# A change to a kernel

A Trainium2 kernel in raw Bass. Each change is traced through the code before it is run; then its result is given, and at the end why.

## The inputs

From the reference program:

~~~python
D_MODEL = 1024
BATCH = 1
SEQ = 256
DEPTH = 2
N_MIXERS = 2
N_RWKV = (DEPTH + N_MIXERS - 1) // N_MIXERS
N_NSA = DEPTH // N_MIXERS
N_VRES = N_RWKV - 1
NORM_EPS = 1e-6
MLP_HIDDEN = 4 * D_MODEL
RWKV_HEAD_DIM = 64
RWKV_HEADS = D_MODEL // RWKV_HEAD_DIM
RWKV_GN_EPS = 64e-5
LORA_DECAY = max(32, int(round(1.8 * D_MODEL ** 0.5 / 32)) * 32)
LORA_ICLR = max(32, int(round(1.8 * D_MODEL ** 0.5 / 32)) * 32)
LORA_VRES = max(32, int(round(1.3 * D_MODEL ** 0.5 / 32)) * 32)
LORA_GATE = max(32, int(round(0.6 * D_MODEL ** 0.8 / 32)) * 32)
NSA_HEAD_DIM = 64
NSA_HEADS = D_MODEL // NSA_HEAD_DIM
NSA_KV_HEADS = NSA_HEADS // 4
NSA_GROUP = NSA_HEADS // NSA_KV_HEADS
CMP_BLOCK = 32
CMP_STRIDE = 16
CMP_HIDDEN = 2 * NSA_HEAD_DIM
SLC_BLOCK = 64
N_SELECT = 16
WINDOW = 512
Q_BLOCK = 64
SEL_BIG = 1e9
NSA_Q_COLS = NSA_HEADS * NSA_HEAD_DIM
NSA_KV_COLS = NSA_KV_HEADS * NSA_HEAD_DIM
NSA_IN_COLS = NSA_Q_COLS + 6 * NSA_KV_COLS + 3 * NSA_HEADS
~~~

The reference program's inputs, by name, type and shape:

~~~text
x: float32 [1, 256, 1024]
mix_norm: float32 [2, 1024]
mlp_norm: float32 [2, 1024]
mlp_w1: float32 [2, 1024, 4096]
mlp_w2: float32 [2, 4096, 1024]
rwkv_mu: float32 [1, 6, 1024]
rwkv_w_in: float32 [1, 1024, 3072]
rwkv_w0: float32 [1, 1024]
rwkv_w1: float32 [1, 1024, 64]
rwkv_w2: float32 [1, 64, 1024]
rwkv_a0: float32 [1, 1024]
rwkv_a1: float32 [1, 1024, 64]
rwkv_a2: float32 [1, 64, 1024]
rwkv_v0: float32 [0, 1024]
rwkv_v1: float32 [0, 1024, 32]
rwkv_v2: float32 [0, 32, 1024]
rwkv_g1: float32 [1, 1024, 160]
rwkv_g2: float32 [1, 160, 1024]
rwkv_k_k: float32 [1, 1024]
rwkv_k_a: float32 [1, 1024]
rwkv_r_k: float32 [1, 16, 64]
rwkv_ln_w: float32 [1, 1024]
rwkv_ln_b: float32 [1, 1024]
rwkv_w_out: float32 [1, 1024, 1024]
nsa_w_in: float32 [1, 1024, 2608]
nsa_cmp_pe: float32 [1, 2, 32, 64]
nsa_cmp_w1: float32 [1, 2, 2048, 128]
nsa_cmp_w2: float32 [1, 2, 128, 64]
nsa_q_norm: float32 [1, 64]
nsa_k_norm: float32 [1, 3, 64]
nsa_w_out: float32 [1, 1024, 1024]
~~~

## The kernel

This version passes the check below. Parts that the changes do not touch are left out, as marked.

~~~python
import math
from contextlib import ExitStack
import concourse.bass as bass
import numpy as np
from concourse import mybir
P = 128
D = 1024
T = 256
FT = D // P
TT = T // P
HID = 4 * D
HT = HID // P
HD = 64
H = D // HD
C = 64
NCH = T // C
SUB = 16
LD, LI, LG = 64, 64, 160
HKV = 4
GRP = H // HKV
CB, CS = 32, 16
NB = T // CS - 1
NQ, NKV = D, HKV * HD
# ... lines 24 to 26 left out
GELU_A, GELU_B = 2 * math.sqrt(2 / math.pi), 0.044715
FAR = 1e30
FLOOR = -1e25
SLOPES = [2.0 ** (-8.0 * (h + 1) / H) for h in range(H)]
UE = 1024
RING = 4
GW = 256
# ... lines 34 to 59 left out
    adc = np.empty((P, TT, H, 16))
# ... lines 61 to 69 left out
    at, off = {}, 0
# ... lines 71 to 83 left out
def rwkv_nsa_trunk(nc, t, out):
# ... lines 85 to 87 left out
    AXX = mybir.AxisListType.X
# ... lines 89 to 91 left out
    def place(name, shape, off=None, dt=f32):
        size = 4 * int(np.prod(shape[1:]))
        if off is None:
            off = base[0]
            base[0] = (off + size + 63) // 64 * 64
        return nc.alloc_sbuf_tensor_at(name, shape, dt, offset=off)
    h = place("h", [P, FT, T])
    raw = place("raw", [P, RING, UE])
    whi = place("whi", [P, RING, UE], dt=r32)
    wlo = place("wlo", [P, RING, UE], dt=r32)
    kept = CONST_AT["unit"][0]
    cst = place("cst", [P, kept])
    par = place("par", [P, 144])
    tiny = place("tiny", [P, 8])
    roots = base[0]
    rs = place("rs", [P, T + TT])
    ri = place("ri", [P, T + TT])
    BLK = 4 * FT * T
    blk = base[0]
    off = lambda n, b=0: blk + n * BLK + b
    misc = blk + 16 * BLK
    A0, B0 = 12, 14
    xh = [place(f"xh{n}", [P, FT, T], off(12 + 2 * n), r32) for n in range(2)]
    xl = [place(f"xl{n}", [P, FT, T], off(13 + 2 * n), r32) for n in range(2)]
# ... lines 116 to 155 left out
    INV = {"L": 1, "sq1": 2, "sq2": 3, "add2": 4, "sq3": 5, "add3": 6, "add4": 7, "m32a": 8, "m32b": 9,
           "m64a": 10, "m64b": 11}
    NINV, NDVE, NACT, NPOOL = 11, 13, 5, 2
# ... lines 159 to 177 left out
    cw1 = place("cw1", [P, 2, CB // 2, P], off(9))
    cw2 = place("cw2", [P, 2, 2, HD], off(14))
    gw = place("gw", [P, FT, NG], off(14, 1024))
    perow = place("perow", [2 * CB, 2, HD], off(14, 2560))
    pec = place("pec", [P, 2 * CB], off(14, 3072))
    Qn = place("Qn", [P, FT, T], off(1))
    kv = place("kv", [P, 4, 2, T], off(2))
# ... lines 185 to 199 stand in the diff
    PcT = place("PcT", [P, TT, HKV, P], off(8, 4096))
    csm = place("csm", [P, 4, TT, H], off(7, 4096))
    SB = [place(f"SB{n}", [P, 4, T], o) for n, o in enumerate([off(0), off(0, 4096), off(11), off(11, 4096)])]
    PT = place("PT", [P, 2, 4, TT, P], off(5))
    qss = place("qss", [P, FT, T], off(0))
# ... lines 205 to 208 left out
    ps = ctx.enter_context(nc.psum_tensor("ps", [P, 8, 512], f32))
    def cc(name, p0=0, p1=P):
        o, w = CONST_AT[name]
        return cst[p0:p1, o:o + w]
    names = ["mix0", "mix1", "mlp0", "mlp1", "mu0", "mu1", "mu2", "mu3", "mu4", "mu5", "w0", "a0",
             "k_k", "k_a", "r_k", "ln_w", "ln_b"]
    pcol = {n: FT * i for i, n in enumerate(names)}
    for i, n in enumerate(["qn", "kn0", "kn1", "kn2"]):
        pcol[n] = FT * len(names) + i
    NPAR = FT * len(names) + 4
    def pv(name, k=0):
        return par[:, pcol[name] + k:pcol[name] + k + 1]
    def kview(w):
        return w.rearrange("(k p) n -> p k n", p=P)
    w_in, w_o = kview(t["rwkv_w_in"][0]), kview(t["rwkv_w_out"][0])
# ... lines 224 to 230 stand in the diff
        U0[name] = n
# ... lines 232 to 238 stand in the diff
        G0[name], EV0[name] = n, ev[who]
        n += cnt
        ev[who] += cnt
    XH0 = {x: 4 * i for i, x in enumerate(["r", "k", "v", "a", "nsa", "b"])}
    XL0 = {"r": ("xl_dve", 0, 4), "k": ("xl_dve", 4, 4), "v": ("xl_dve", 8, 4), "a": ("xl_dve", 12, 8),
# ... lines 244 to 250 stand in the diff
            sems[name] = ctx.enter_context(nc.semaphore(name))
        return sems[name]
    with ctx:
        raw_in = [sem(f"raw_in{s}") for s in range(RING)]
        hi_ready = sem("hi_ready")
        lo_ready = sem("lo_ready")
        unit_used = sem("unit_used")
        ev_act = sem("ev_act")
        ev_dve = sem("ev_dve")
        block = ctx.enter_context(nc.Block())
        @block.sync
        def _(sp):
# ... lines 263 to 265 left out
            sp.dma_start(par[:, 0:NPAR], t["par"]).then_inc(sem("par_in"), 16)
            def load(u, src):
                s = u % RING if isinstance(u, int) else None
                dst = raw[:, s, :].rearrange("p (k n) -> p k n", n=GW)
                if u >= RING:
                    sp.wait_ge(lo_ready, u - RING + 1)
                sp.dma_start(dst, src).then_inc(raw_in[s], 16)
            def pairs(name, view, col0, lo, hi):
                for j in range(lo, hi):
                    c0 = col0 + (j // 2) * GW
# ... lines 276 to 294 left out
            def compress_piece(n):
# ... lines 296 to 298 left out
                if n < 4:
                    a, b = n // 2, n % 2
                    src = t["nsa_cmp_w1"][0].rearrange("b (a l d) m -> a d b l m", a=2, l=CB // 2)[a]
# ... lines 302 to 306 left out
                if n == 5:
                    sp.dma_start(gw[:, :, :], n_in[:, :, NQ + 6 * NKV:]).then_inc(cs, 16)
            def mlp_loads(n1, n2, v1, v2):
                pairs(n1, v1, 0, 0, 4)
                for i in range(1, 8):
                    pairs(n1, v1, 0, 4 * i, 4 * i + 4)
                    if n1 == "a1" and i >= 2:
                        compress_piece(i - 2)
                with sp.Fori(0, 4) as i:
                    for j in range(8):
                        sp.wait_ge(lo_ready, i * 8 + (U0[n2] + j - RING + 1))
# ... lines 318 to 328 stand in the diff
                sp.wait_ge(sem("out_ready"), q + 1)
                sp.dma_start(out[0, q * P:(q + 1) * P, :], otok[:, q, :]).then_inc(sem("stored"), 16)
            sp.wait_ge(sem("stored"), 16 * TT)
        @block.tensor
        def _(pe):
            mm = nc.tensor.matmul
            emptied = [(ev_act if w == "act" else ev_dve, EV0[n] + i + 1) for n, count, w in GROUPS for i in range(count)]
            def group_free(name, g):
                if G0[name] + g >= 2:
                    pe.wait_ge(*emptied[G0[name] + g - 2])
# ... lines 339 to 341 left out
                    pe.wait_ge(sem("att_lower"), HKV * (n // 2) + HKV)
# ... lines 343 to 346 left out
            def unit_mm(slot, bank0, kbase, ktiles, hi, lo, x=None):
                for k in range(4):
                    kk = kbase + k
                    if x and k % 2 == 0:
                        parts(x, kk // 2)
                    for m in range(2):
                        o = ps[:, bank0 + m, 0:T]
                        c0 = k * GW + m * P
                        wh, wl = whi[:, slot, c0:c0 + P], wlo[:, slot, c0:c0 + P]
                        mm(o, wh, hi[:, kk, :], start=(kk == 0), stop=False)
                        mm(o, wh, lo[:, kk, :], start=False, stop=False)
                        last = mm(o, wl, hi[:, kk, :], start=False, stop=(kk == ktiles - 1))
                return last
            def linear8(name, hi, lo, x=None, between=None, groups=4, after_unit=None):
                for g in range(groups):
                    group_free(name, g)
                    for j in range(2):
                        u = U0[name] + 2 * g + j
                        pe.wait_ge(lo_ready, u + 1)
                        last = unit_mm(u % RING, 2 * (g % 2), 4 * j, FT, hi, lo, x if g == 0 else None)
                        last.then_inc(unit_used, 1)
                        if after_unit:
                            after_unit(2 * g + j)
                    if between:
                        between(g)
# ... lines 372 to 393 left out
            def hsel(k):
                return cc("hsel")[:, H - 2 - 2 * k:2 * H - 2 - 2 * k]
            def hspread(k):
                return spread[:, k * P:(k + 1) * P]
# ... lines 398 to 656 left out
            def mlp_pe(n1, n2, hi, lo, x, i_norm):
# ... lines 658 to 671 left out
                with pe.Fori(0, 2) as i:
                    for g in range(2):
                        pe.wait_ge(ev_dve, i * 2 + (EV0[n2] + g - 1))
                        for j in range(8):
                            if g == 0:
                                pe.wait_ge(sem("hid_ready"), done + 2 * j + 2)
                            pe.wait_ge(lo_ready, i * 16 + (U0[n2] + 8 * g + j + 1))
                            unit_mm(j % RING, 2 * g, 4 * j, HT, hh, hl).then_inc(unit_used, 1)
            mlp_pe("a1", "a2", xh[0], xl[0], "a", 1)
            def between_kc(g):
# ... lines 682 to 688 stand in the diff
                    for k in range(FT):
                        mm(ps[0:NG, 4, 0:T], gw[:, k, :], xn[:, k, :], start=(k == 0), stop=(k == FT - 1))
                    nc.tensor.transpose(ps[:, 5, 0:2 * CB], perow[:, :, :], cst[0:2 * CB, 0:2 * CB])\
                        .then_inc(sem("nsa_pe"), 1)
                if g == 1:
                    pe.wait_ge(sem("gates_r"), 1)
                    pe.wait_ge(sem("pe_col"), 1)
# ... lines 696 to 791 stand in the diff
                        k = 2 * j + i
                        qe = slice(HD * e, HD * e + HD)
                        last = mm(ps[:, 2 * (n % 2) + e, i * T:i * T + w], Qn[qe, k, q * P:(q + 1) * P],
                                  kd[qe, b, j, 0:w], start=True, stop=True)
                last.then_inc(sem("s_pe2"), 1)
            def transposes(n):
# ... lines 798 to 801 left out
                for s in range(q + 1):
                    for i in range(4):
                        last = nc.tensor.transpose(ps[:, 4 + s, i * P:(i + 1) * P],
                                                   SB[n % 4][:, i, s * P:(s + 1) * P], cc("ident"))
                last.then_inc(sem("t_pe"), 1)
            def weighted(n):
# ... lines 808 to 842 stand in the diff
            for q in range(TT):
                for k in range(FT):
                    if q == 0 and k % 2 == 0:
                        pe.wait_ge(ev_dve, EV0["b2"] + k // 2 + 1)
# ... lines 847 to 850 left out
        def _(act):
# ... lines 852 to 854 left out
            def step(ins):
                cnt[0] += 1
                ins.then_inc(aown, 1)
            def settle():
                act.wait_ge(aown, cnt[0])
# ... lines 860 to 865 left out
            def ahead(u):
                if u + RING < NU:
                    split(u + RING)
# ... lines 869 to 1087 left out
            def aheads(name, g):
                ahead(U0[name] + 2 * g)
                ahead(U0[name] + 2 * g + 1)
            ahead(U0["kc"])
# ... lines 1092 to 1147 stand in the diff
                w = (q + 1) * P
                act.wait_ge(sem("mx_ready"), n + 1)
# ... lines 1150 to 1155 left out
                act.sem_inc(sem("p_ready"), 1)
            def pt_copy(n):
# ... lines 1158 to 1161 left out
                A(PT[:, n % 2, :, 0:q + 1, :].rearrange("p i s t -> p s i t"),
                  ps[:, 4:5 + q, :].rearrange("p s (i t) -> p s i t", t=P), ACT.Copy).then_inc(sem("pt_read"), 1)
            def out_upper(g):
                j, q = g // 2, g % 2
                act.wait_ge(sem("pv_pe"), 2 * g + 2)
                A(xh[1][:, 2 * j:2 * j + 2, q * P:(q + 1) * P], ps[:, 6 + g % 2, 0:2 * P].rearrange("p (m t) -> p m t", t=P),
                  ACT.Copy).then_inc(sem("att_upper"), 1)
# ... lines 1169 to 1176 stand in the diff
            residual_act("o1", 3, "mlp1")
            mlp_act("b1", "b2", 3, 16, None)
# ... lines 1179 to 1183 left out
        def _(dve):
# ... lines 1185 to 1187 left out
            def step(ins):
                cnt[0] += 1
                ins.then_inc(down, 1)
            def settle():
                dve.wait_ge(down, cnt[0])
# ... lines 1193 to 1196 left out
            def ahead(u):
                if u + RING < NU:
                    rest((u + RING) % RING, u + RING + 1)
# ... lines 1200 to 1216 left out
            def lower(x, b, n):
                part = slice(2 * n, 2 * n + 2)
# ... lines 1219 to 1238 left out
                v.reciprocal(ri[:, 0:w], rs[:, 0:w]).then_inc(sem("ri_ready"), 1)
                dve.wait_ge(sem("ri_ready"), i)
            def normal(count):
                return ri[:, 0:T].unsqueeze(1).broadcast_to([P, count, T])
            def ahead2(name, j):
                ahead(U0[name] + j)
                ahead(U0[name] + j + 1)
# ... lines 1246 to 1507 left out
            def scaled(name, g, dst):
                dve.wait_ge(unit_used, U0[name] + 2 * g + 2)
                v.tensor_tensor(dst, ps[:, 2 * (g % 2):2 * (g % 2) + 2, 0:T], normal(2), ALU.mult).then_inc(ev_dve, 1)
# ... lines 1511 to 1513 left out
            dve.sem_inc(sem("xn_ready"), 1)
            ahead(U0["kc"])
            inverse_root(2)
            scaled("kc", 0, kv[:, 0, :, :])
# ... lines 1518 to 1525 stand in the diff
            dve.wait_ge(sem("pe_col"), 1)
            dve.wait_ge(ev_dve, EV0["kc"] + 2)
            for b in range(2):
                for j in range(HKV):
                    e, m = j % 2, j // 2
                    for half in range(2):
# ... lines 1532 to 1590 stand in the diff
                    src = slice(HD * e, HD * e + HD)
                    g = par[src, pcol[f"kn{b + 1}"]:pcol[f"kn{b + 1}"] + 1]
# ... lines 1593 to 1624 stand in the diff
                j, q, b = items[n]
# ... lines 1626 to 1646 left out
            def out_lower(g):
                j, q = g // 2, g % 2
                part = (slice(None), slice(2 * j, 2 * j + 2), slice(q * P, (q + 1) * P))
                dve.wait_ge(sem("att_upper"), g + 1)
                v.tensor_tensor(xl[1][part], ps[:, 6 + g % 2, 0:2 * P].rearrange("p (m t) -> p m t", t=P), xh[1][part].bitcast(f32),
                                ALU.subtract).then_inc(sem("att_lower"), 1)
            NI = len(items)
            for n in range(NI + 1):
                if n < NI:
# ... lines 1656 to 1661 stand in the diff
                out_lower(g)
# ... lines 1663 to 1665 left out
        def _(pool):
# ... lines 1667 to 1687 left out
                g.memset(XS[half][:, :, :, :], 0.0).then_inc(sem("zeroed"), 1)
            pool.wait_ge(sem("zeroed"), 2)
# ... lines 1690 to 1699 left out
            for c in range(NCH - 1):
                pool.wait_ge(sem("y_scaled"), c + 1)
                tok = slice(c * C, (c + 1) * C)
                y = YF[c % 2][:, :, :]
                g.tensor_tensor(y, y, Gt[:, :, tok], ALU.mult).then_inc(sem("y_gated"), 1)
                pool.wait_ge(sem("y_gated"), 2 * c + 1)
                g.tensor_tensor(y, y, t11[:, :, tok], ALU.add).then_inc(sem("y_gated"), 1)
# ... lines 1707 to 1713 stand in the diff
                j = n // 4
                pool.wait_ge(sem("cof_ready"), n + 1)
                x = SB[n % 4][:, :, 0:w]
                g.tensor_tensor(x, x, cof[:, q, b, 4 * j:4 * j + 4].unsqueeze(2).broadcast_to([P, 4, w]), ALU.mult)\
# ... lines 1718 to 1721 left out
_VECTORS = ["mix_norm", "mlp_norm", "rwkv_mu", "rwkv_w0", "rwkv_a0", "rwkv_k_k", "rwkv_k_a", "rwkv_r_k", "rwkv_ln_w", "rwkv_ln_b"]
_HEAD_VECTORS = ["nsa_q_norm", "nsa_k_norm"]
def kernel(**inputs):
# ... lines 1725 to 1732 left out
    rows = [np.asarray(inputs[name]).reshape(-1, P) for name in _VECTORS]
    rows += [np.tile(np.asarray(inputs[name]).reshape(-1, HD), (1, 2)) for name in _HEAD_VECTORS]
# ... lines 1735 to 1750 left out
~~~

## The check

Each version is built for the chip and then run in the instruction-level simulator with its race detector on. The run must end, and the outputs must be finite and agree with the reference within bounds. A version can fail by a data race, a semaphore race, a deadlock, NaN or inf, wrong values, a read of memory that it has not written, or a refusal by the build. The simulator fills memory that was never written with NaN and refuses most reads of bytes that still belong to an earlier tile.

## Change 1, to the kernel above

~~~diff
--- before.py
+++ after.py
@@ -185,15 +185,15 @@
     vt = place("vt", [P, 2, TT, NKV], off(3))
     gat = place("gat", [P, TT, NG], off(3, 4096))
     kcm = place("kcm", [P, HKV, 2, 16], off(7, 6144))
-    hid = place("hid", [P, 2, HKV * NB], off(3, 4864))
-    gu = place("gu", [P, 2, HKV * NB], off(3, 5376))
+    hid = place("hid", [P, HKV * 16], off(3, 4864))
+    gu = place("gu", [P, 2, HKV * 16], off(3, 5376))
     hpad = place("hpad", [P, HKV, 4, 32], off(3, 5888))
     kd = place("kd", [P, 2, HKV, T], off(4))
-    Zc = place("Zc", [P, 2, CB // 2, HKV * NB], off(5))
+    Zc = place("Zc", [P, 2, CB // 2, HKV * 16], off(5))
     ksq = place("ksq", [P, 2, 2, T], off(6))
-    ht = place("ht", [HKV * NB, 2, P], off(6, 4096))
+    ht = place("ht", [P, P], off(6, 4096))
     gcol = place("gcol", [NG, T], off(6, 6144))
-    gt = place("gt", [HKV * NB, 2, P], off(6, 5120))
+    gt = place("gt", [P, P], off(6, 5120))
     qkr = place("qkr", [H, 4, T], misc + 4224)
     vblk = place("vblk", [P, HKV, 4 * HD], off(7))
     Sc = place("Sc", [P, TT, H, 32], off(8))
@@ -224,7 +224,7 @@
     n_in, n_o = kview(t["nsa_w_in"][0]), kview(t["nsa_w_out"][0])
     m1 = [kview(t["mlp_w1"][i]) for i in range(2)]
     m2 = [kview(t["mlp_w2"][i]) for i in range(2)]
-    UNITS = [("r", 8), ("k", 8), ("v", 8), ("o0", 8), ("a1", 32), ("a2", 32), ("kc", 4), ("q", 8), ("kv", 8),
+    UNITS = [("r", 8), ("k", 8), ("v", 8), ("o0", 8), ("a1", 32), ("a2", 32), ("kc", 4), ("ks", 4), ("q", 8), ("vv", 4),
              ("o1", 8), ("b1", 32), ("b2", 32)]
     U0, n = {}, 0
     for name, cnt in UNITS:
@@ -232,7 +232,7 @@
         n += cnt
     NU = n
     GROUPS = [("r", 4, "act"), ("k", 4, "act"), ("v", 4, "act"),
-              ("o0", 4, "dve"), ("a1", 16, "dve"), ("a2", 4, "dve"), ("kc", 2, "dve"), ("q", 4, "dve"), ("kv", 2, "dve"),
+              ("o0", 4, "dve"), ("a1", 16, "dve"), ("a2", 4, "dve"), ("kc", 2, "dve"), ("ks", 2, "dve"), ("q", 4, "dve"),
               ("vv", 2, "act"), ("o1", 4, "dve"), ("b1", 16, "dve"), ("b2", 4, "dve")]
     G0, EV0, n, ev = {}, {}, 0, {"act": 0, "dve": 0}
     for name, cnt, who in GROUPS:
@@ -244,7 +244,8 @@
            "nsa": ("xl_dve", 20, 8), "b": ("xl_dve", 28, 8)}
     MIX0 = {x: 4 * i for i, x in enumerate(["r", "k", "w", "a", "v", "g"])}
     KK_PE = {"kk_sum": 1, "kk_spread": 2, "rk_sum": 3}
-    NSA_PE = {"gate": 1, "cmp": 2, "cmp2": 3, "q_sum": 4, "kc": 5, "k_sum": 6, "k_spread": 7, "sc": 8, "pct": 9}
+    NSA_PE = {"gate": 1, "k_sum": 2, "cmp": 3, "k_spread": 4, "cmp2": 5, "q_sum0": 6, "kc": 7, "q_sum1": 8, "sc": 9,
+              "pct0": 10, "pct1": 11}
     sems = {}
     def sem(name):
         if name not in sems:
@@ -318,11 +319,14 @@
                         sp.dma_start(raw[:, j % RING, :].rearrange("p (k n) -> p k n", n=GW),
                                      v2[:, 4 * j:4 * j + 4, ds(i * GW, GW)]).then_inc(raw_in[j % RING], 16)
             mlp_loads("a1", "a2", m1[0], m2[0])
+            def branches(name, which):
+                for j in range(4):
+                    c0 = NQ + which[j // 2] * NKV
+                    load(U0[name] + j, n_in[:, 4 * (j % 2):4 * (j % 2) + 4, c0:c0 + GW])
             pairs("kc", n_in, NQ, 0, 4)
+            branches("ks", (2, 4))
             pairs("q", n_in, 0, 0, 8)
-            for j in range(8):
-                c0 = NQ + [2, 4, 3, 5][j // 2] * NKV
-                load(U0["kv"] + j, n_in[:, 4 * (j % 2):4 * (j % 2) + 4, c0:c0 + GW])
+            branches("vv", (3, 5))
             pairs("o1", n_o, 0, 0, 8)
             mlp_loads("b1", "b2", m1[1], m2[1])
             for q in range(TT):
@@ -682,7 +686,7 @@
                 if g == 0:
                     mean_pe(2)
             linear8("kc", xh[0], xl[0], "nsa", between_kc, groups=2)
-            def between_q(g):
+            def between_ks(g):
                 if g == 0:
                     pe.wait_ge(sem("cmp_in"), 16 * 9)
                     pe.wait_ge(sem("xn_ready"), 1)
@@ -696,96 +700,79 @@
                     for q in range(TT):
                         last = nc.tensor.transpose(ps[:, 5, q * 64:q * 64 + NG], gcol[:, q * P:(q + 1) * P], cst[0:NG, 0:NG])
                     last.then_inc(sem("rows_T"), 1)
-                if g == 2:
+            linear8("ks", xh[0], xl[0], between=between_ks, groups=2)
+            def q_sum(half):
+                o = ps[0:H, 6, 0:T] if half == 0 else ps[0:H, 4, T:2 * T]
+                pe.wait_ge(sem("qsq"), half + 1)
+                for k in range(4):
+                    last = mm(o, hsel(4 * half + k), qss[:, 4 * half + k, :], start=(k == 0), stop=(k == 3))
+                last.then_inc(sem("nsa_pe"), 1)
+            def q_spread(half):
+                bank = 6 if half == 0 else 4
+                pe.wait_ge(sem("q_inv"), half + 1)
+                for i in range(4):
+                    last = mm(ps[:, bank + i // 2, (i % 2) * T:(i % 2 + 1) * T], hspread(4 * half + i), qkr[:, 1, :],
+                              start=True, stop=True)
+                last.then_inc(sem("q_spread"), 1)
+            def between_q(g):
+                if g == 0:
+                    pe.wait_ge(sem("ksq_r"), 1)
+                    for k in range(4):
+                        last = mm(ps[0:H, 7, 0:T], hsel(k), ksq[:, k // 2, k % 2, :], start=(k == 0), stop=(k == 3))
+                    last.then_inc(sem("nsa_pe"), 1)
                     pe.wait_ge(sem("zc"), 1)
+                    pe.wait_ge(sem("zeroed"), 3)
                     pe.wait_ge(sem("gates_r"), 1)
-                    for b in range(2):
-                        for l in range(CB // 2):
-                            last = mm(ps[0:HKV * NB, 4, b * P:(b + 1) * P], Zc[:, b, l, :], cw1[:, b, l, :],
+                    for l in range(CB // 2):
+                        for b in range(2):
+                            last = mm(ps[64 * b:64 * b + 64, 4, 0:P], Zc[:, b, l, :], cw1[:, b, l, :],
                                       start=(l == 0), stop=(l == CB // 2 - 1))
                     last.then_inc(sem("nsa_pe"), 1)
-                if g == 3:
+                if g == 1:
+                    pe.wait_ge(sem("k_inv"), 1)
+                    pe.wait_ge(sem("gelu_in"), 1)
+                    pe.wait_ge(sem("gates_r"), 2)
+                    for k in range(4):
+                        last = mm(ps[:, 4 + k // 2, (k % 2) * T:(k % 2 + 1) * T], hspread(k), qkr[:, 3, :],
+                                  start=True, stop=True)
+                    last.then_inc(sem("nsa_pe"), 1)
                     pe.wait_ge(sem("hid_rows"), 1)
-                    pe.wait_ge(sem("gates_r"), 2)
-                    for b in range(2):
-                        last = nc.tensor.transpose(ps[:, 5, b * 64:b * 64 + HKV * NB], ht[:, b, :], cst[0:HKV * NB, 0:HKV * NB])
-                    last.then_inc(sem("rows_T"), 1)
-            linear8("q", xh[0], xl[0], between=between_q)
-            def q_spread(half):
-                for i in range(4):
-                    last = mm(ps[:, 6 + i // 2, (i % 2) * T:(i % 2 + 1) * T], hspread(4 * half + i), qkr[:, 1, :],
-                              start=True, stop=True)
-                last.then_inc(sem("q_spread"), 1)
-            def between_kv(g):
-                if g == 0:
+                    nc.tensor.transpose(ps[:, 7, 0:P], ht[:, :], cc("ident")).then_inc(sem("rows_T"), 1)
+                if g == 2:
+                    pe.wait_ge(sem("kd_ready"), 4)
                     pe.wait_ge(sem("hid_k"), 1)
-                    mm(ps[:, 5, 0:HKV * NB], cw2[:, 0, :, :], hid[:, 0, :], start=True, stop=True)
+                    mm(ps[:, 5, 0:HKV * 16], cw2[:, 0, :, :], hid[:, :], start=True, stop=True)
                     for j in range(HKV):
                         last = mm(ps[:, 5, 128 + j * HD:128 + (j + 1) * HD], hpad[:, j, :, :], cw2[:, 1, 0, :],
                                   start=True, stop=True)
                     last.then_inc(sem("nsa_pe"), 1)
-                    pe.wait_ge(sem("qsq"), 1)
-                    for k in range(FT):
-                        last = mm(ps[0:H, 6, 0:T], hsel(k), qss[:, k, :], start=(k == 0), stop=(k == FT - 1))
-                    last.then_inc(sem("nsa_pe"), 1)
-                if g == 1:
+                    q_sum(0)
+                if g == 3:
                     pe.wait_ge(sem("kcsq"), 1)
-                    mm(ps[:, 4, 0:HKV * NB], cc("pair"), gu[:, 0, :], start=True, stop=True).then_inc(sem("nsa_pe"), 1)
-                    pe.wait_ge(sem("q_inv"), 1)
+                    mm(ps[:, 4, 0:HKV * 16], cc("pair"), gu[:, 0, :], start=True, stop=True).then_inc(sem("nsa_pe"), 1)
                     q_spread(0)
-                if g == 2:
-                    pe.wait_ge(sem("q_scaled"), 1)
-                    q_spread(1)
-                    pe.wait_ge(sem("ksq_r"), 1)
-                    pe.wait_ge(sem("kcrs"), 1)
-                    for k in range(4):
-                        last = mm(ps[0:H, 4, 0:T], hsel(k), ksq[:, k // 2, k % 2, :], start=(k == 0), stop=(k == 3))
-                    last.then_inc(sem("nsa_pe"), 1)
-                if g == 3:
-                    pe.wait_ge(sem("k_inv"), 1)
-                    pe.wait_ge(sem("vblk_r"), 4)
-                    pe.wait_ge(sem("kcm_r"), 2)
-                    for k in range(4):
-                        last = mm(ps[:, 4 + k // 2, (k % 2) * T:(k % 2 + 1) * T], hspread(k), qkr[:, 3, :],
-                                  start=True, stop=True)
-                    last.then_inc(sem("nsa_pe"), 1)
-                    pe.wait_ge(sem("q_scaled"), 2)
+            linear8("q", xh[0], xl[0], between=between_q)
+            def values(j, bank0):
+                u = U0["vv"] + j
+                pe.wait_ge(lo_ready, u + 1)
+                for k in range(4):
+                    kk_ = 4 * (j % 2) + k
                     for q in range(TT):
-                        for k in range(FT):
-                            o = q * T + k * 32
-                            last = mm(ps[:, 6, o:o + 32], Qn[:, k, q * P:(q + 1) * P], kcm[:, k // 2, :, :],
-                                      start=True, stop=True)
-                    last.then_inc(sem("nsa_pe"), 1)
-            for g, tok in enumerate([0, 0, 1, 1]):
-                group_free("vv" if tok else "kv", g % 2)
-                for j in range(2):
-                    u = U0["kv"] + 2 * g + j
-                    pe.wait_ge(lo_ready, u + 1)
-                    if not tok:
-                        last = unit_mm(u % RING, 2 * (g % 2), 4 * j, FT, xh[0], xl[0])
-                    else:
-                        for k in range(4):
-                            kk_ = 4 * j + k
-                            for q in range(TT):
-                                o = ps[:, 2 * (g % 2) + q, 0:GW]
-                                tq = slice(q * P, (q + 1) * P)
-                                wh = whi[:, u % RING, k * GW:(k + 1) * GW]
-                                wl = wlo[:, u % RING, k * GW:(k + 1) * GW]
-                                mm(o, xh[0][:, kk_, tq], wh, start=(kk_ == 0), stop=False)
-                                mm(o, xh[0][:, kk_, tq], wl, start=False, stop=False)
-                                last = mm(o, xl[0][:, kk_, tq], wh, start=False, stop=(kk_ == FT - 1))
-                    last.then_inc(unit_used, 1)
-                between_kv(g)
+                        o = ps[:, bank0 + q, 0:GW]
+                        tq = slice(q * P, (q + 1) * P)
+                        wh = whi[:, u % RING, k * GW:(k + 1) * GW]
+                        wl = wlo[:, u % RING, k * GW:(k + 1) * GW]
+                        mm(o, xh[0][:, kk_, tq], wh, start=(kk_ == 0), stop=False)
+                        mm(o, xh[0][:, kk_, tq], wl, start=False, stop=False)
+                        last = mm(o, xl[0][:, kk_, tq], wh, start=False, stop=(kk_ == FT - 1))
+                last.then_inc(unit_used, 1)
             items = [(j, q, b) for j in range(HKV) for q in range(TT) for b in range(2)]
-            pe.wait_ge(ev_dve, EV0["kv"] + 2)
-            pe.wait_ge(ev_act, EV0["vv"] + 2)
             def scores(n):
                 j, q, b = items[n]
                 if n >= 2:
                     pe.wait_ge(sem("s_read"), n - 1)
                 if n < 2:
-                    pe.wait_ge(sem("kd_ready"), 2 * n + 2)
-                    pe.wait_ge(sem("kd_copied"), 2 * n + 2)
+                    pe.wait_ge(sem("kd_copied"), 4)
                 w = (q + 1) * P
                 for i in range(2):
                     for e in range(2):
@@ -808,35 +795,64 @@
                 j, q, b = items[n]
                 g = n // 2
                 bank = 6 + g % 2
-                if b == 0:
-                    if g >= 2:
-                        pe.wait_ge(sem("att_lower"), g - 1)
-                    for m in range(2):
-                        mm(ps[:, bank, m * P:(m + 1) * P], vblk[:, j, m * P:(m + 1) * P], PcT[:, q, j, :],
-                           start=(m == 0), stop=False, skip_group_check=True)
+                if b == 0 and g >= 2:
+                    pe.wait_ge(sem("att_lower"), g - 1)
+                if b == 0 and g == 1:
+                    pe.wait_ge(sem("pct_r"), 2)
                 pe.wait_ge(sem("pt_read"), n + 1)
                 for s in range(q + 1):
                     for e in range(2):
                         half = slice(HD * e, HD * e + HD)
                         last = mm(ps[half, bank, 0:2 * P], vt[:, b, s, j * HD:(j + 1) * HD],
                                   PT[:, n % 2, :, s, :].rearrange("p (m a) t -> p m a t", a=2)[:, :, e, :],
-                                  start=False, stop=(b == 1 and s == q), skip_group_check=True)
+                                  start=(b == 0 and s == 0), stop=False, skip_group_check=True)
+                if b == 1:
+                    if g == 0:
+                        pe.wait_ge(sem("pct_r"), 1)
+                    for m in range(2):
+                        last = mm(ps[:, bank, m * P:(m + 1) * P], vblk[:, j, m * P:(m + 1) * P], PcT[:, q, j, :],
+                                  start=False, stop=True, skip_group_check=True)
                 last.then_inc(sem("pv_pe"), 1)
+            def compressed_T(q):
+                for j in range(HKV):
+                    last = nc.tensor.transpose(ps[:, 7, j * P:(j + 1) * P], Sc[:, q, 4 * j:4 * j + 4, :], cc("ident"))
+                last.then_inc(sem("nsa_pe"), 1)
+            q_sum(1)
+            group_free("vv", 0)
+            values(0, 0)
+            pe.wait_ge(sem("kcm_r"), 2)
+            pe.wait_ge(sem("vblk_r"), 4)
+            q_spread(1)
+            values(1, 0)
+            pe.wait_ge(sem("q_scaled"), 1)
+            pe.wait_ge(sem("hid_k"), 1)
+            values(2, 6)
+            pe.wait_ge(ev_act, EV0["vv"] + 1)
             scores(0)
+            pe.wait_ge(ev_dve, EV0["q"] + 4)
             scores(1)
-            pe.wait_ge(sem("pc_ready"), 1)
+            pe.wait_ge(sem("q_scaled"), 2)
             for q in range(TT):
-                for j in range(HKV):
-                    last = nc.tensor.transpose(ps[:, 4 + q, j * P:(j + 1) * P], Sc[:, q, 4 * j:4 * j + 4, :], cc("ident"))
+                for k in range(FT):
+                    o = q * T + k * 32
+                    last = mm(ps[:, 5, o:o + 32], Qn[:, k, q * P:(q + 1) * P], kcm[:, k // 2, :, :],
+                              start=True, stop=True)
             last.then_inc(sem("nsa_pe"), 1)
+            values(3, 6)
             scores(2)
-            pe.wait_ge(sem("pct_r"), 1)
             for n in range(len(items)):
                 if n + 3 < len(items):
                     scores(n + 3)
+                if n == 2:
+                    pe.wait_ge(sem("csub"), 1)
                 transposes(n)
+                if n == 1:
+                    pe.wait_ge(ev_act, EV0["vv"] + 2)
                 if n >= 1:
                     weighted(n - 1)
+                if n == 1 or n == 2:
+                    pe.wait_ge(sem("pc_ready"), 1)
+                    compressed_T(n - 1)
             weighted(len(items) - 1)
             linear8("o1", xh[1], xl[1], "o1")
             mlp_pe("b1", "b2", xh[0], xl[0], "b", 3)
@@ -1092,56 +1108,65 @@
             root(2)
             ahead(U0["kc"] + 1)
             aheads("kc", 1)
-            aheads("q", 0)
+            aheads("ks", 0)
             act.wait_ge(sem("gates_in"), 1)
             A(gcol[:, :], gcol[:, :], ACT.Sigmoid).then_inc(sem("gates_r"), 1)
-            aheads("q", 1)
+            act.wait_ge(ev_dve, EV0["ks"] + 2)
+            A(ksq[:, :, :, :], kv[:, 2:4, :, :], ACT.Square).then_inc(sem("ksq_r"), 1)
+            aheads("ks", 1)
             act.wait_ge(sem("rows_T"), 1)
             A(gat[:, :, :], ps[:, 5, 0:128].rearrange("p (q n) -> p q n", q=TT)[:, :, 0:NG], ACT.Copy)\
                 .then_inc(sem("gates_r"), 1)
-            aheads("q", 2)
+            aheads("q", 0)
+            act.wait_ge(sem("nsa_pe"), NSA_PE["k_sum"])
+            A(qkr[:, 2, :], ps[0:H, 7, 0:T], ACT.Sqrt, bias=tiny[0:H, 0:1], scale=1.0 / HD).then_inc(sem("k_root"), 1)
             act.wait_ge(sem("gelu_in"), 1)
-            A(gt[:, :, :], gt[:, :, :], ACT.Sigmoid, scale=GELU_A).then_inc(sem("gelu_sig"), 1)
-            aheads("q", 3)
-            act.wait_ge(ev_dve, EV0["q"] + 4)
-            A(qss[:, :, :], Qn[:, :, :], ACT.Square).then_inc(sem("qsq"), 1)
-            aheads("kv", 0)
-            act.wait_ge(sem("nsa_pe"), NSA_PE["cmp2"])
-            act.wait_ge(sem("hid_k"), 1)
-            A(gu[:, 0, :], ps[:, 5, 0:HKV * NB], ACT.Square).then_inc(sem("kcsq"), 1)
-            act.wait_ge(sem("zeroed"), 5)
-            for a in range(4):
-                o = vblk[32 * a:32 * a + 32, :, a * HD:(a + 1) * HD]
-                i_ = ps[32 * a:32 * a + 32, 5, 128:128 + HKV * HD].rearrange("p (j n) -> p j n", n=HD)
-                A(o, i_, ACT.Copy).then_inc(sem("vblk_r"), 1)
-            act.wait_ge(sem("nsa_pe"), NSA_PE["q_sum"])
-            A(qkr[:, 0, :], ps[0:H, 6, 0:T], ACT.Sqrt, bias=tiny[0:H, 3:4]).then_inc(sem("q_root"), 1)
-            aheads("kv", 1)
-            act.wait_ge(sem("nsa_pe"), NSA_PE["kc"])
-            A(gu[:, 1, :], ps[:, 4, 0:HKV * NB], ACT.Sqrt, bias=tiny[:, 0:1], scale=1.0 / HD).then_inc(sem("kcrs"), 1)
-            act.wait_ge(ev_dve, EV0["kv"] + 2)
-            A(ksq[:, :, :, :], kv[:, 2:4, :, :], ACT.Square).then_inc(sem("ksq_r"), 1)
-            def values(b):
-                act.wait_ge(unit_used, U0["kv"] + 2 * b + 6)
-                act.wait_ge(sem("ri_ready"), 2)
-                step(A(vt[:, b, 0, :], ps[:, 2 * b, 0:T], ACT.Copy, scale=ri[:, T:T + 1]))
-                settle()
-                A(vt[:, b, 1, :], ps[:, 2 * b + 1, 0:T], ACT.Copy, scale=ri[:, T + 1:T + 2]).then_inc(ev_act, 1)
-                aheads("kv", 2 + b)
-            values(0)
-            act.wait_ge(sem("nsa_pe"), NSA_PE["k_sum"])
-            A(qkr[:, 2, :], ps[0:H, 4, 0:T], ACT.Sqrt, bias=tiny[0:H, 0:1], scale=1.0 / HD).then_inc(sem("k_root"), 1)
-            values(1)
+            A(gt[:, :], gt[:, :], ACT.Sigmoid, scale=GELU_A).then_inc(sem("gelu_sig"), 1)
+            def square_q(half):
+                part = slice(4 * half, 4 * half + 4)
+                act.wait_ge(ev_dve, EV0["q"] + 2 * half + 2)
+                A(qss[:, part, :], Qn[:, part, :], ACT.Square).then_inc(sem("qsq"), 1)
+            def root_q(half):
+                act.wait_ge(sem("nsa_pe"), NSA_PE[f"q_sum{half}"])
+                rows = ps[0:H, 6, 0:T] if half == 0 else ps[0:H, 4, T:2 * T]
+                if half:
+                    act.wait_ge(sem("q_spread"), 1)
+                A(qkr[:, 0, :], rows, ACT.Sqrt, bias=tiny[0:H, 3:4]).then_inc(sem("q_root"), 1)
+            aheads("q", 1)
+            square_q(0)
             for b in range(2):
                 for e in range(2):
                     act.wait_ge(sem("kd_ready"), 2 * b + e + 1)
                     own, other = (slice(HD * x, HD * x + HD) for x in (e, 1 - e))
                     view = kd[:, b, :, :].rearrange("p (m a) t -> p m a t", a=2)
                     A(view[other, :, e, :], view[own, :, e, :], ACT.Copy).then_inc(sem("kd_copied"), 1)
-            act.wait_ge(sem("csub"), 1)
-            A(Sc[:, :, :, 0:16], Sc[:, :, :, 0:16], ACT.Exp).then_inc(sem("cexp"), 1)
-            act.wait_ge(sem("nsa_pe"), NSA_PE["pct"])
-            A(PcT[:, :, :, :].rearrange("p q j n -> p q (j n)"), ps[:, 4:6, :], ACT.Copy).then_inc(sem("pct_r"), 1)
+            aheads("q", 2)
+            act.wait_ge(sem("nsa_pe"), NSA_PE["cmp2"])
+            act.wait_ge(sem("hid_k"), 1)
+            A(gu[:, 0, :], ps[:, 5, 0:HKV * 16], ACT.Square).then_inc(sem("kcsq"), 1)
+            act.wait_ge(sem("zeroed"), 5)
+            for a in range(4):
+                o = vblk[32 * a:32 * a + 32, :, a * HD:(a + 1) * HD]
+                i_ = ps[32 * a:32 * a + 32, 5, 128:128 + HKV * HD].rearrange("p (j n) -> p j n", n=HD)
+                A(o, i_, ACT.Copy).then_inc(sem("vblk_r"), 1)
+            root_q(0)
+            square_q(1)
+            act.wait_ge(sem("nsa_pe"), NSA_PE["kc"])
+            A(gu[:, 1, :], ps[:, 4, 0:HKV * 16], ACT.Sqrt, bias=tiny[:, 0:1], scale=1.0 / HD).then_inc(sem("kcrs"), 1)
+            aheads("q", 3)
+            root_q(1)
+            def values(b):
+                act.wait_ge(unit_used, U0["vv"] + 2 * b + 2)
+                act.wait_ge(sem("ri_ready"), 2)
+                bank = 6 * b
+                step(A(vt[:, b, 0, :], ps[:, bank, 0:T], ACT.Copy, scale=ri[:, T:T + 1]))
+                settle()
+                A(vt[:, b, 1, :], ps[:, bank + 1, 0:T], ACT.Copy, scale=ri[:, T + 1:T + 2]).then_inc(ev_act, 1)
+            def compressed_copy(q):
+                act.wait_ge(sem("nsa_pe"), NSA_PE[f"pct{q}"])
+                A(PcT[:, q, :, :].rearrange("p j n -> p (j n)"), ps[:, 7, :], ACT.Copy).then_inc(sem("pct_r"), 1)
+            values(0)
+            aheads("vv", 0)
             items = [(j, q, b) for j in range(HKV) for q in range(TT) for b in range(2)]
             def exps(n):
                 j, q, b = items[n]
@@ -1169,8 +1194,17 @@
             for n in range(len(items) + 2):
                 if n < len(items):
                     exps(n)
+                if n == 0:
+                    act.wait_ge(sem("csub"), 1)
+                    A(Sc[:, :, :, 0:16], Sc[:, :, :, 0:16], ACT.Exp).then_inc(sem("cexp"), 1)
+                if n == 1:
+                    values(1)
                 if n >= 2:
                     pt_copy(n - 2)
+                if n == 3 or n == 4:
+                    compressed_copy(n - 3)
+                if n == 5 or n == 6:
+                    ahead(U0["vv"] + n - 3)
                 if n >= 5 and n % 2 == 1:
                     out_upper((n - 5) // 2)
             out_upper(len(items) // 2 - 1)
@@ -1518,8 +1552,8 @@
             ahead(U0["kc"] + 1)
             ahead2("kc", 2)
             scaled("kc", 1, kv[:, 1, :, :])
-            ahead2("q", 0)
-            scaled("q", 0, Qn[:, 0:2, :])
+            ahead2("ks", 0)
+            scaled("ks", 0, kv[:, 2, :, :])
             dve.wait_ge(sem("nsa_pe"), NSA_PE["gate"])
             v.tensor_tensor(gcol[:, :], ps[0:NG, 4, 0:T], ri[0:NG, 0:T], ALU.mult).then_inc(sem("gates_in"), 1)
             v.tensor_copy(pec[:, :], ps[:, 5, 0:2 * CB]).then_inc(sem("pe_col"), 1)
@@ -1532,59 +1566,28 @@
                         src = kv[HD * e:HD * e + HD, b, m, CS * half:CS * half + CS * NB].rearrange("p (n l) -> p l n", l=CS)
                         emb = pec[HD * e:HD * e + HD, b * CB + CS * half:b * CB + CS * half + CS].unsqueeze(2)\
                             .broadcast_to([HD, CS, NB])
-                        step(v.tensor_tensor(Zc[HD * half:HD * half + HD, b, :, j * NB:(j + 1) * NB], src, emb, ALU.add))
+                        step(v.tensor_tensor(Zc[HD * half:HD * half + HD, b, :, j * 16:j * 16 + NB], src, emb, ALU.add))
                 if b == 0:
-                    scaled("q", 1, Qn[:, 2:4, :])
-                    ahead2("q", 2)
+                    scaled("ks", 1, kv[:, 3, :, :])
+                    ahead2("ks", 2)
             settle()
             dve.sem_inc(sem("zc"), 1)
-            scaled("q", 2, Qn[:, 4:6, :])
-            ahead2("q", 4)
-            dve.wait_ge(sem("nsa_pe"), NSA_PE["cmp"])
-            step(v.tensor_copy(ht[:, :, :], ps[0:HKV * NB, 4, 0:2 * P].rearrange("p (b n) -> p b n", b=2)))
-            settle()
-            step(v.tensor_tensor(gt[:, :, :], ht[:, :, :], ht[:, :, :], ALU.mult))
-            settle()
-            step(v.tensor_scalar(gt[:, :, :], gt[:, :, :], GELU_B, 1.0, ALU.mult, ALU.add))
-            settle()
-            v.tensor_tensor(gt[:, :, :], gt[:, :, :], ht[:, :, :], ALU.mult).then_inc(sem("gelu_in"), 1)
-            dve.wait_ge(sem("gelu_sig"), 1)
-            v.tensor_tensor(ht[:, :, :], ht[:, :, :], gt[:, :, :], ALU.mult).then_inc(sem("hid_rows"), 1)
-            scaled("q", 3, Qn[:, 6:8, :])
-            ahead2("q", 6)
-            dve.wait_ge(sem("rows_T"), 2)
-            dve.wait_ge(sem("zeroed"), 5)
-            step(v.tensor_copy(hid[:, 0, :], ps[:, 5, 0:HKV * NB]))
-            step(v.tensor_copy(hpad[:, :, :, 0:NB], ps[:, 5, 64:64 + HKV * NB].rearrange("p (j n) -> p j n", n=NB).unsqueeze(2)
-                               .broadcast_to([P, HKV, 4, NB])))
-            settle()
-            dve.sem_inc(sem("hid_k"), 1)
-            scaled("kv", 0, kv[:, 2, :, :])
-            ahead2("kv", 0)
-            dve.wait_ge(sem("q_root"), 1)
-            v.reciprocal(qkr[:, 1, :], qkr[:, 0, :]).then_inc(sem("q_inv"), 1)
-            scaled("kv", 1, kv[:, 3, :, :])
-            ahead2("kv", 2)
-            def scale_q(half):
-                x = Qn[:, 4 * half:4 * half + 4, :].rearrange("p (b k) t -> p b (k t)", b=2)
-                dve.wait_ge(sem("q_spread"), half + 1)
-                v.scalar_tensor_tensor(x, x, pv("qn"), ps[:, 6:8, :], ALU.mult, ALU.mult).then_inc(sem("q_scaled"), 1)
-            dve.wait_ge(sem("qsq"), 1)
-            scale_q(0)
-            dve.wait_ge(sem("kcrs"), 1)
-            step(v.reciprocal(gu[:, 1, :], gu[:, 1, :]))
-            settle()
-            dve.wait_ge(sem("zeroed"), 6)
-            for e in range(2):
-                q = slice(HD * e, HD * e + HD)
-                view = lambda x: x.rearrange("p (j n) -> p j n", n=NB)
-                v.scalar_tensor_tensor(kcm[q, :, e, 0:NB], view(ps[q, 5, 0:HKV * NB]), par[q, pcol["kn0"]:pcol["kn0"] + 1],
-                                       view(gu[q, 1, :]), ALU.mult, ALU.mult).then_inc(sem("kcm_r"), 1)
-            ahead2("kv", 4)
-            scale_q(1)
+            scaled("q", 0, Qn[:, 0:2, :])
+            ahead2("q", 0)
             dve.wait_ge(sem("k_root"), 1)
             v.reciprocal(qkr[:, 3, :], qkr[:, 2, :]).then_inc(sem("k_inv"), 1)
-            ahead2("kv", 6)
+            dve.wait_ge(sem("nsa_pe"), NSA_PE["cmp"])
+            step(v.tensor_copy(ht[:, :], ps[:, 4, 0:P]))
+            settle()
+            step(v.tensor_tensor(gt[:, :], ht[:, :], ht[:, :], ALU.mult))
+            settle()
+            step(v.tensor_scalar(gt[:, :], gt[:, :], GELU_B, 1.0, ALU.mult, ALU.add))
+            settle()
+            v.tensor_tensor(gt[:, :], gt[:, :], ht[:, :], ALU.mult).then_inc(sem("gelu_in"), 1)
+            dve.wait_ge(sem("gelu_sig"), 1)
+            v.tensor_tensor(ht[:, :], ht[:, :], gt[:, :], ALU.mult).then_inc(sem("hid_rows"), 1)
+            scaled("q", 1, Qn[:, 2:4, :])
+            ahead2("q", 2)
             dve.wait_ge(sem("nsa_pe"), NSA_PE["k_spread"])
             for b in range(2):
                 for e in range(2):
@@ -1593,32 +1596,68 @@
                     dst = kd[src, b, :, :].rearrange("p (m a) t -> p m a t", a=2)[:, :, e, :]
                     v.scalar_tensor_tensor(dst, kv[src, 2 + b, :, :], g, ps[src, 4 + b, :].rearrange("p (m t) -> p m t", t=T),
                                            ALU.mult, ALU.mult).then_inc(sem("kd_ready"), 1)
+            dve.wait_ge(sem("rows_T"), 2)
+            dve.wait_ge(sem("zeroed"), 6)
+            step(v.tensor_copy(hid[:, :], ps[:, 7, 0:HKV * 16]))
+            step(v.tensor_copy(hpad[:, :, :, 0:NB], ps[:, 7, 64:64 + HKV * 16].rearrange("p (j n) -> p j n", n=16)[:, :, 0:NB]
+                               .unsqueeze(2).broadcast_to([P, HKV, 4, NB])))
+            settle()
+            dve.sem_inc(sem("hid_k"), 1)
+            scaled("q", 2, Qn[:, 4:6, :])
+            ahead2("q", 4)
+            def inverse_q(half):
+                dve.wait_ge(sem("q_root"), half + 1)
+                v.reciprocal(qkr[:, 1, :], qkr[:, 0, :]).then_inc(sem("q_inv"), 1)
+            def scale_q(half):
+                x = Qn[:, 4 * half:4 * half + 4, :].rearrange("p (b k) t -> p b (k t)", b=2)
+                bank = 6 if half == 0 else 4
+                dve.wait_ge(sem("q_spread"), half + 1)
+                dve.wait_ge(sem("qsq"), half + 1)
+                v.scalar_tensor_tensor(x, x, pv("qn"), ps[:, bank:bank + 2, :], ALU.mult, ALU.mult).then_inc(sem("q_scaled"), 1)
+            inverse_q(0)
+            scaled("q", 3, Qn[:, 6:8, :])
+            scale_q(0)
+            dve.wait_ge(sem("kcrs"), 1)
+            step(v.reciprocal(gu[:, 1, :], gu[:, 1, :]))
+            settle()
+            dve.wait_ge(sem("zeroed"), 7)
+            for e in range(2):
+                q = slice(HD * e, HD * e + HD)
+                view = lambda x: x.rearrange("p (j n) -> p j n", n=16)[:, :, 0:NB]
+                v.scalar_tensor_tensor(kcm[q, :, e, 0:NB], view(ps[q, 5, 0:HKV * 16]), par[q, pcol["kn0"]:pcol["kn0"] + 1],
+                                       view(gu[q, 1, :]), ALU.mult, ALU.mult).then_inc(sem("kcm_r"), 1)
+            inverse_q(1)
+            ahead2("q", 6)
+            scale_q(1)
+            ahead2("vv", 0)
+            gv = gat[:, :, :].rearrange("p q (h b) -> p q h b", b=3)
             adc = cc("adc").rearrange("p (q h n) -> p q h n", q=TT, n=16)
-            dve.wait_ge(sem("nsa_pe"), NSA_PE["sc"])
-            step(v.tensor_tensor(Sc[:, :, :, 0:NB], ps[:, 6, :].rearrange("p (q h n) -> p q h n", q=TT, n=16)[:, :, :, 0:NB],
-                                 adc[:, :, :, 0:NB], ALU.add))
-            settle()
-            step(v.tensor_reduce(csm[:, 0, :, :], Sc[:, :, :, 0:NB], AXX, ALU.max))
-            settle()
-            step(v.tensor_scalar(csm[:, 0, :, :], csm[:, 0, :, :], FLOOR, None, ALU.max))
-            settle()
             cb = lambda n: csm[:, n, :, :].unsqueeze(3).broadcast_to([P, TT, H, NB])
-            v.tensor_tensor(Sc[:, :, :, 0:NB], Sc[:, :, :, 0:NB], cb(0), ALU.subtract).then_inc(sem("csub"), 1)
-            dve.wait_ge(sem("cexp"), 1)
-            step(v.tensor_reduce(csm[:, 1, :, :], Sc[:, :, :, 0:NB], AXX, ALU.add))
-            settle()
-            step(v.tensor_scalar(csm[:, 1, :, :], csm[:, 1, :, :], 1e-30, None, ALU.max))
-            settle()
-            step(v.reciprocal(csm[:, 2, :, :], csm[:, 1, :, :]))
-            settle()
-            gv = gat[:, :, :].rearrange("p q (h b) -> p q h b", b=3)
-            dve.wait_ge(sem("gates_r"), 2)
-            step(v.tensor_tensor(csm[:, 3, :, :], csm[:, 2, :, :], gv[:, :, :, 0], ALU.mult))
-            settle()
-            step(v.tensor_tensor(Sc[:, :, :, 0:NB], Sc[:, :, :, 0:NB], cb(3), ALU.mult))
-            step(v.memset(Sc[:, :, :, NB:16], 0.0))
-            settle()
-            dve.sem_inc(sem("pc_ready"), 1)
+            def compressed_scores():
+                dve.wait_ge(sem("nsa_pe"), NSA_PE["sc"])
+                step(v.tensor_tensor(Sc[:, :, :, 0:NB], ps[:, 5, :].rearrange("p (q h n) -> p q h n", q=TT, n=16)[:, :, :, 0:NB],
+                                     adc[:, :, :, 0:NB], ALU.add))
+                settle()
+                step(v.tensor_reduce(csm[:, 0, :, :], Sc[:, :, :, 0:NB], AXX, ALU.max))
+                settle()
+                step(v.tensor_scalar(csm[:, 0, :, :], csm[:, 0, :, :], FLOOR, None, ALU.max))
+                settle()
+                v.tensor_tensor(Sc[:, :, :, 0:NB], Sc[:, :, :, 0:NB], cb(0), ALU.subtract).then_inc(sem("csub"), 1)
+            def compressed_gates():
+                dve.wait_ge(sem("cexp"), 1)
+                step(v.tensor_reduce(csm[:, 1, :, :], Sc[:, :, :, 0:NB], AXX, ALU.add))
+                settle()
+                step(v.tensor_scalar(csm[:, 1, :, :], csm[:, 1, :, :], 1e-30, None, ALU.max))
+                settle()
+                step(v.reciprocal(csm[:, 2, :, :], csm[:, 1, :, :]))
+                settle()
+                dve.wait_ge(sem("gates_r"), 2)
+                step(v.tensor_tensor(csm[:, 3, :, :], csm[:, 2, :, :], gv[:, :, :, 0], ALU.mult))
+                settle()
+                step(v.tensor_tensor(Sc[:, :, :, 0:NB], Sc[:, :, :, 0:NB], cb(3), ALU.mult))
+                step(v.memset(Sc[:, :, :, NB:16], 0.0))
+                settle()
+                dve.sem_inc(sem("pc_ready"), 1)
             items = [(j, q, b) for j in range(HKV) for q in range(TT) for b in range(2)]
             dist = cc("dist")
             def soft(n):
@@ -1656,6 +1695,12 @@
                     soft(n)
                 if n >= 1:
                     coefficient(n - 1)
+                if n == 1:
+                    compressed_scores()
+                if n == 2:
+                    compressed_gates()
+                if n == 5 or n == 6:
+                    ahead(U0["vv"] + n - 3)
                 if n >= 6 and n % 2 == 0:
                     out_lower((n - 6) // 2)
             for g in range(NI // 2 - 2, NI // 2):
@@ -1707,7 +1752,8 @@
                 pool.wait_ge(sem("yh_ready"), c + 1)
                 g.tensor_tensor(yl[:, :, tok], y, yh[:, :, tok].bitcast(f32), ALU.subtract).then_inc(sem("yl_ready"), 1)
             pool.wait_ge(sem("nsa_pe"), NSA_PE["gate"])
-            for x in (hpad[:, :, :, :], vblk[:, :, :], Sc[:, :, :, :], kcm[:, :, :, :]):
+            last_block = Zc[:, :, :, :].rearrange("p b l (j n) -> p (b l j) n", n=16)[:, :, NB:16]
+            for x in (last_block, hpad[:, :, :, :], vblk[:, :, :], Sc[:, :, :, :], kcm[:, :, :, :]):
                 g.memset(x, 0.0).then_inc(sem("zeroed"), 1)
             for n, (q, b) in enumerate([(q, b) for _ in range(HKV) for q in range(TT) for b in range(2)]):
                 w = (q + 1) * P
~~~

### Trace

1. Hunks in order.
- Buffers: `hid`, `gu`, `Zc` go to 16 columns per head; `ht`, `gt` become `[P, P]`.
- `UNITS`/`GROUPS`: "kv" splits into "ks" (before q) and "vv" (after q).
- `NSA_PE` gets 11 values.
- Sync: `branches` reorders loads.
- PE: `between_ks`, `q_sum`, `q_spread`, new `between_q`, `values`, reordered `weighted`, `compressed_T`; banks 4 to 7 are reassigned.
- ACT: halves of square and root, values(1) and compressed softmax inside the item loop.
- DVE: the same reordering.
- Pool: one more memset, so `zeroed` runs to 7.

2. Space. A block is 4*8*256 = 8192 bytes. `hid` ends at 4864+256 = 5120, `gu` at 5376+512 = 5888, and `hpad` at 5888+2048 = 7936. `Zc` is 2*16*64*4 = 8192 bytes, exactly block 5. `ht` ends at 4608, `gt` at 5632, `gcol` at 7168. No overlap arises inside these blocks.

3. Counts. kc 4 + ks 4 + q 8 + vv 4 = 20 units, the same as kc 4 + q 8 + kv 8. DVE drains kc0, kc1, ks0, ks1, q0 to q3, matching `GROUPS`. `group_free("vv", 0)` waits for q2, the previous user of banks 0 and 1.
PE order of `nsa_pe`: gate 1, k_sum 2, cmp 3, k_spread 4, cmp2 5, q_sum0 6, kc 7, q_sum1 8, sc 9, pct 10 and 11. This equals the table.

4. Is the sixteenth `Zc` column written before PE reads it? Pool's `last_block` memset makes `zeroed` 3 after the two `XS` memsets, and PE has `pe.wait_ge(sem("zeroed"), 3)`. hpad is 4, vblk 5, Sc 6, kcm 7. DVE waits 6 before hpad and 7 before kcm; ACT waits 5 before vblk. DVE's own `Zc` writes cover columns j*16 to j*16+14, disjoint from column 15.

5. cmp writes `ps[64 * b:64 * b + 64, 4, 0:P]` with b inside l, so two groups are open in bank 4. They lie in quadrants 0-1 and 2-3. By the Trainium skill's PSUM page, `first_mm` clears bits only over the quadrants written, so neither group clears the other. The transpose of `ht` then gives columns b*64 + j*16 + n in bank 7, which `hid` and `hpad` read at 0 and 64.

6. Banks through q, group by group.
- k_sum goes to bank 7, read by ACT (`k_root`). The `ht` transpose into bank 7 comes after PE's `k_inv` wait, which follows that read.
- k_spread in banks 4 and 5 waits `gelu_in` (ht copied out) and `gates_r` 2 (gates copied out).
- cmp2 in bank 5 waits `kd_ready` 4.
- q_sum(0) is in bank 6, and q_spread(0) in banks 6 and 7 waits `q_inv` 1, after DVE's `hid_k` copies from bank 7.
- kc goes to `ps[:, 4, 0:HKV * 16]`, after `kcsq`, itself after `kd_ready` 4.

7. Next is `q_sum(1)`, with `o = ps[0:H, 4, T:2 * T]`. Does anything finish the read of kc in bank 4 first? That read is ACT's `A(gu[:, 1, :], ps[:, 4, 0:HKV * 16], ACT.Sqrt, ...).then_inc(sem("kcrs"), 1)`.
ACT's order is `root_q(0)`, `square_q(1)` (raises `qsq` to 2), wait for `NSA_PE["kc"]`, then this Sqrt, `aheads("q", 3)`, `root_q(1)`.
PE's order is kc (`nsa_pe` 7), `q_spread(0)` after `q_inv` 1, then `q_sum(1)` with `pe.wait_ge(sem("qsq"), half + 1)`, that is 2.

8. `qsq` reaches 2 before the Sqrt, not after it. `q_inv` 1 follows `root_q(0)`, also earlier. The only waits on `kcrs` now are in DVE (`dve.wait_ge(sem("kcrs"), 1)`), and PE's `kcm_r` wait, which would carry it, stands after `q_sum(1)` and `values(0, 0)`. The removed code had `pe.wait_ge(sem("kcrs"), 1)` ahead of its write to bank 4.
So the matmuls write bank 4, partitions 0-15, columns 256-511, while ACT may read bank 4, partitions 0-127, columns 0-63. The bytes differ; the bank and quadrant 0 do not.
The Trainium skill's PSUM page says a TensorE write and a ScalarE read on one bank and quadrant collide even on disjoint columns, and that the hardware does not arbitrate. The timing is tight too: the end of `square_q(1)` releases PE, and the Sqrt is the very next ACT instruction.

9. Remaining banks. `root_q(1)` reads after `q_sum1`. q_spread(1) in banks 4 and 5 waits `q_inv` 2, `kcm_r` 2 and `vblk_r` 4. DVE's kcm read of bank 5 follows ACT's bank 5 reads through `kcrs`, since ScalarE is strict FIFO. `values(2, 6)` waits `q_scaled` 1. sc in bank 5 waits `q_scaled` 2; `scores(0)` waits `ev_act` vv+1, and `scores(1)` waits q+4.

10. Item loop, first trips. At n=1 PE waits vv+2, then weighted(0) uses bank 6 and compressed_T(0) bank 7. At n=2 transposes reach bank 5 after `csub`; weighted(1) waits `pct_r` 1, so compressed_T(1) does not overwrite bank 7 under ACT's copy. weighted(2), in bank 7, waits `pct_r` 2. Middle trip: n=8 gives items (2,0,0), with weighted(7) closing group 3 after its `att_lower` wait at item 6. The last, weighted(15), is in bank 7.
`start=(b == 0 and s == 0)` opens each 64-partition half over all 256 columns, and vblk then adds onto set bits.

11. Deadlock. ACT's `csub` wait at n=0 needs DVE's coefficient(0), which needs the `p_ready` already raised by exps(0), and sc, issued before the loop. compressed_gates needs `cexp`, the next ACT instruction. pct_r 1 needs ACT trip 3, hence scores(3), issued at PE trip 0. DVE's `ahead2("q", 6)` needs `q_root` 2, which needs q_sum(1), issued before any vv unit. No cycle appears in the printed lines; the bodies of `exps`, `soft` and `coefficient` are partly left out.

12. Weighing. Layout, counts, zeroing, accumulation and the item loop close. One access stays open: `q_sum(1)` writes bank 4 with no order against ACT's kc Sqrt read of the same bank and quadrant. The columns are disjoint, so numbers could survive in a simulator, but the bank access is unordered on every schedule. The forecast is a PSUM bank conflict reported as a data race; a pass remains possible if only overlapping bytes are compared.

Verdict before the run: it fails with a data race (chance of passing: 27 in 100).

### Result

The version failed with a data race.

~~~text
PsumBankConflict: PSUM bank conflict (core 0): PE WRITE(ps) and the earlier Activation READ(ps) both use PSUM bank 4, partitions 0-31, and nothing orders them: the earlier instruction is Activation instruction #302 and engine PE is only synchronized with Activation instructions through #301.
Prior Instruction I-6108 : ACT Activation wait:S[nsa_pe]>=7 out=[dt.float32@gu_144_set+64:[[128, 128], [1, 64]]] in=[dt.float32@ps_set+2048:[[4096, 128], [1, 64]], dt.float32@tiny_55_set:[[8, 128], [1, 1]], 0.015625, 0] func=ActivationFunctionType.Sqrt  update:S[kcrs]++1
Current Instruction I-4085 :  PE Matmult wait:S[qsq]>=2 out=[dt.float32@ps_set+2304:[[4096, 16], [1, 256]]] in=[dt.float32@qss_162_set+1024:[[2048, 128], [1, 256]], dt.float32@cst_53_set+902:[[2078, 128], [1, 16]]] start_tensor_calc=True stop_tensor_calc=False tile_size=(128, 32) tile_position=(0, 0) 
~~~

## Trying a fix

Steps 7 and 8 found it. The message's Activation #302 (`gu`, bank 4, updates `kcrs`) is the kc Sqrt; its PE Matmult (waits `qsq` 2) is `q_sum(1)`. PE needs `kcrs` 1 before that write. No other printed bank handover shows the same gap.

~~~diff
--- before.py
+++ after.py
@@ -818,4 +818,5 @@
                     last = nc.tensor.transpose(ps[:, 7, j * P:(j + 1) * P], Sc[:, q, 4 * j:4 * j + 4, :], cc("ident"))
                 last.then_inc(sem("nsa_pe"), 1)
+            pe.wait_ge(sem("kcrs"), 1)
             q_sum(1)
             group_free("vv", 0)
~~~

The wait puts every `q_sum(1)` matmul after the Sqrt that reads bank 4. It cannot close a cycle: `kcrs` needs kc and the fourth q group's drain, both issued earlier on PE, and ACT asks for `q_sum1` only afterwards. `kcrs` has one increment, so no count moves. The remaining risk is a second fault that the stopped run hid, in the value groups, the item loop or the left-out bodies; the printed handovers there look ordered. Chance of passing: 85 in 100.

The patched version passed the check.

The run confirms that ordering `q_sum(1)` behind `kcrs` closes the conflict and that no other fault stops the check; the patched version was not run on a chip. It cures the fault by holding `q_sum(1)`, and what follows it on PE, until the Sqrt is done. The forecast's "both issued earlier on PE" is false for the drain: DVE runs it in `scaled("q", 3, Qn[:, 6:8, :])`; PE issues only its matmuls.

## Why change 1 failed

The deciding rule is in the Trainium skill's PSUM page: a TensorE write and a ScalarE read in one bank and 32-partition quadrant collide, even on disjoint columns. By that page an overlap on a chip raises `PSUM_COLLISION`, and the read mostly returns wrong data. Not run on a chip.

Before the change, `pe.wait_ge(sem("kcrs"), 1)` stood ahead of the `k_sum` write to bank 4.

The trace in hindsight. The forecast of the failure was right. Steps 7 and 8 decided it, and they hold.

The result settles step 12's doubt, "if only overlapping bytes are compared": the checker counts bank and quadrant, as it reports partitions 0-31 for a 16-partition write. Step 11 rests partly on left-out bodies of `exps`, `soft` and `coefficient`. The patched version, the same but for this wait, supports the closed checks of banks and deadlock in the simulator only.

To carry over. When a rewrite moves an access into a PSUM bank that another engine used before it, check that some wait ahead of the access is raised by that earlier use or by something ordered after it, comparing bank and quadrant instead of columns. For each removed wait, find the access whose end it waited for, and what now orders the next use of that bank and quadrant by another engine after that access.
